# A change to a kernel

A Trainium2 kernel in Tile. Each change is traced through the code before it is run; then its result is given, and at the end why.

## The inputs

From the reference program:

~~~python
D_MODEL = 1024
BATCH = 1
SEQ = 2048
DEPTH = 1
D_MIX = D_MODEL
CONV_CH = D_MIX // 2
CONV_WIDTH = 31
FOX_HEADS = 8
FOX_HEAD_DIM = 64
FOX_WIDTH = FOX_HEADS * FOX_HEAD_DIM
Q_BLOCK = 128
N_MEM = 256
MEM_HEADS = 4
MEM_HEAD_DIM = 128
MEM_INNER = MEM_HEADS * MEM_HEAD_DIM
D_FF = 4 * D_MODEL
EPS = 1e-6
NEG_INF = -1e30
IN_COLS = 2 * CONV_CH + 3 * FOX_WIDTH + FOX_HEADS
kernel_name = "hymba_conformer_fox_sandwich_memory"
_drawn_inputs = setup_inputs
def setup_inputs(seed: int = 0) -> dict:
    key = jax.random.key(seed)
    ks = jax.random.split(key, 24)
    nrm = lambda k, shape, fan_in: jax.random.normal(k, shape, jnp.float32) * (fan_in ** -0.5)
    gain = lambda k, shape: 1.0 + 0.05 * jax.random.normal(k, shape, jnp.float32)
    small = lambda k, shape: 0.02 * jax.random.normal(k, shape, jnp.float32)
    L = DEPTH
    return {
        "x": jax.random.normal(ks[0], (BATCH, SEQ, D_MODEL), jnp.float32),
        "mem": jax.random.normal(ks[1], (BATCH, N_MEM, D_MODEL), jnp.float32),
        "norm_mix_pre": gain(ks[2], (L, D_MODEL)),
        "norm_mix_post": gain(ks[3], (L, D_MODEL)),
        "w_in": nrm(ks[4], (L, D_MODEL, IN_COLS), D_MODEL),
        "b_forget": jax.random.uniform(ks[5], (L, FOX_HEADS), jnp.float32, 1.0, 5.0),
        "conv_w": nrm(ks[6], (L, CONV_WIDTH, CONV_CH), CONV_WIDTH),
        "conv_b": small(ks[7], (L, CONV_CH)),
        "conv_ln_g": gain(ks[8], (L, CONV_CH)),
        "conv_ln_b": small(ks[9], (L, CONV_CH)),
        "w_out": nrm(ks[10], (L, D_MIX, D_MODEL), D_MIX),
        "norm_mem_pre": gain(ks[11], (L, D_MODEL)),
        "norm_mem_post": gain(ks[12], (L, D_MODEL)),
        "norm_memkv": gain(ks[13], (L, D_MODEL)),
        "w_mq": nrm(ks[14], (L, D_MODEL, MEM_INNER), D_MODEL),
        "w_mk": nrm(ks[15], (L, D_MODEL, MEM_INNER), D_MODEL),
        "w_mv": nrm(ks[16], (L, D_MODEL, MEM_INNER), D_MODEL),
        "w_mo": nrm(ks[17], (L, MEM_INNER, D_MODEL), MEM_INNER),
        "norm_mlp_pre": gain(ks[18], (L, D_MODEL)),
        "norm_mlp_post": gain(ks[19], (L, D_MODEL)),
        "w_up": nrm(ks[20], (L, D_MODEL, D_FF), D_MODEL),
        "w_down": nrm(ks[21], (L, D_FF, D_MODEL), D_FF),
    }
def setup_inputs(seed=0):
    import zlib
    import numpy as np
    out = dict(_drawn_inputs(seed))
    spreads = {}
    factors = {'conv_ln_b': 4.148}
    for name, (base, spread) in spreads.items():
        noise = np.random.default_rng([zlib.crc32(name.encode()), seed]).standard_normal(out[name].shape)
        drawn = base * np.exp(spread * noise) if base else spread * noise
        out[name] = __import__('jax').numpy.asarray(drawn.astype(out[name].dtype))
    for name, factor in factors.items():
        out[name] = (out[name] * factor).astype(out[name].dtype)
    return out
~~~

## The kernel

This version passes the check below. Parts that the changes do not touch are left out, as marked.

~~~python
from contextlib import ExitStack, contextmanager
import numpy as np
import concourse.bass as bass
import concourse.tile as tile
from concourse import mybir
from concourse._compat import with_exitstack
from concourse.masks import make_identity
F32 = mybir.dt.float32
F32R = mybir.dt.float32r
AF = mybir.ActivationFunctionType
ALU = mybir.AluOpType
AX = mybir.AxisListType
PSUM = bass.MemoryType.PSUM
DRAM = bass.MemoryType.DRAM
P = 128
S = 2048
D = 1024
KT = D // P
TC = 512
NCH = S // TC
HALF = 1024
NH = 8
DH = 64
CONV = 31
PAD = CONV - 1
CCH = 512
NMEM = 256
MH = 4
DFF = 4096
EPS = 1e-6
NEG = -1e30
# ... lines 32 to 46 stand in the diff
    pinned = False
    def __init__(self, tc, engine):
        self.tc, self.engine = tc, engine
    def __getattr__(self, name):
        op = getattr(self.engine, name)
        def issue(*args, **kw):
            ins = op(*args, **kw)
# ... lines 54 to 57 left out
class Trunk:
    def __init__(self, ctx, tc, ins, out):
# ... lines 60 to 67 left out
        self.sb = pool("sb")
        self.pp = pool("ps", space=PSUM)
        self.dr = pool("dr", space=DRAM)
    def _t(self, pool, shape, dt, tag, bufs, name):
        self.n += 1
        return pool.tile(shape, dt, name=f"{name}_{self.n}", tag=tag, bufs=bufs)
    def tile(self, tag, shape, dt=F32, name="t"):
        return self._t(self.sb, shape, dt, tag, BUFS[tag], name)
    def ps(self, tag, shape=(P, TC)):
        return self._t(self.pp, list(shape), F32, tag, BUFS[tag], tag)
    def st(self, shape, dt=F32, name="st"):
        return self._t(self.sb, shape, dt, "st", 12, name)
    def dram(self, shape, dt=F32, name="d"):
        self.n += 1
        return self.dr.tile(shape, dt, name=f"{name}_{self.n}", tag=f"{name}_{self.n}")
# ... lines 83 to 88 left out
    def load(self, dst, src):
        self.nc.gpsimd.dma_start(dst, src)
    def store(self, dst, src):
        self.nc.sync.dma_start(dst, src)
    def add(self, out, a, b):
        self.v.tensor_tensor(out=out, in0=a, in1=b, op=ALU.add)
    def mul(self, out, a, b):
        self.v.tensor_tensor(out=out, in0=a, in1=b, op=ALU.mult)
    def split(self, hi, lo, x):
        self.a.copy(hi, x)
        self.v.tensor_tensor(out=lo, in0=x, in1=hi.bitcast(F32), op=ALU.subtract)
    def scaled_split(self, hi, lo, x, s):
        self.a.activation(hi, x, AF.Copy, scale=s)
        self.v.scalar_tensor_tensor(
            out=lo, in0=x, scalar=s, in1=hi.bitcast(F32), op0=ALU.mult, op1=ALU.subtract)
    def weight(self, src, shape, into=None, g=MAIN):
        with self.ahead(SCHED["hw"]):
            raw = self.tile("wr", [P] + shape, F32, "wr")
            self.nc.sync.dma_start(raw, src)
            if into is None:
# ... lines 109 to 111 left out
            self.split(hi, lo, raw)
        return hi, lo
    def wtiles(self, src, g=MAIN):
        wh, wl = self.weight(src, [KT, P], g=g)
        return [(wh[:, k], wl[:, k]) for k in range(KT)]
    def mm3(self, ps, lhs, rhs, first=True, last=True):
        mm = self.nc.tensor.matmul
        n = len(lhs)
        for j, ((ah, al), (bh, bl)) in enumerate(zip(lhs, rhs)):
# ... lines 121 to 123 left out
    def square_sum(self, ss, x, first, tag):
# ... lines 125 to 129 left out
        self.add(ss, ss, sq)
    def token_mean(self, ss, mean):
        n = ss.shape[1] // P
        ps = self.ps("stat")
# ... lines 134 to 136 left out
    def token_rstd(self, ss, mean):
        n = ss.shape[1] // P
        r = self.st([P, 4], name="rstd")[:, :n]
        self.a.activation(r, self.token_mean(ss, mean), AF.Sqrt, bias=self.eps, scale=1.0)
        self.v.reciprocal(r, r)
        return r
    def spread(self, r):
        n = r.shape[1]
        ps = self.ps("stat")
        for t in range(n):
            self.nc.tensor.matmul(ps[:, t * P : (t + 1) * P], r[:, t : t + 1].to_broadcast([P, P]), self.ident,
                                  start=True, stop=True)
        return ps[:, : n * P]
    @staticmethod
    def ktiles(hl):
        his, los = hl
        return [(his[k // 4][:, k % 4], los[k // 4][:, k % 4]) for k in range(KT)]
    def pair8(self, w, name, tags):
        ts = [self.tile(tag, [P, 4, w], F32R, name) for tag in tags]
        return ts[0::2], ts[1::2]
# ... lines 157 to 164 stand in the diff
        self.v.memset(self.mean_d, 1.0 / D)
        self.v.memset(self.mean_c, 1.0 / CCH)
        self.eps = ct([P, 1], "eps")
        self.v.memset(self.eps, EPS)
        self.a.activation(self.st([P, 1], name="warm"), self.eps, AF.Sqrt)
        self.g = ct([P, 7, KT], "gains")
        self.cw = ct([P, 4, CONV], "convw")
        self.cvec = ct([P, 3, 4], "cvec")
# ... lines 173 to 183 stand in the diff
        self.d_k = [[self.dram([2, 2, DH, HALF], name="dk") for _ in range(2)] for _ in range(4)]
        self.d_q = [[self.dram([2, 2, DH + 2, TC], name="dq") for _ in range(NCH)] for _ in range(4)]
# ... lines 186 to 191 stand in the diff
        self.d_x1 = [self.dram([P, KT, TC], name="dx1") for _ in range(NCH)]
        self.d_x2 = [self.dram([P, KT, TC], name="dx2") for _ in range(NCH)]
    def setup_late(self):
        nc, i = self.nc, self.i
        self.load(self.cw, i["conv_w"])
        self.load(self.cvec, i["cvec"])
        self.load(self.bf, i["b_forget"])
        z = self.tile("vs", [P, PAD], name="zpad")
        self.v.memset(z, 0.0)
        for t in range(4):
            self.store(self.d_u[t][:, :PAD], z)
        one = self.tile("mu", [NH, 2 * TC], name="one")
        self.v.memset(one, 1.0)
        for h in range(2):
            self.load(self.d_kx[h][:, 2], one[:, :HALF])
        for t in range(4):
            for c in range(NCH):
                self.load(self.d_q[t][c][:, :, DH:].rearrange("e l o t -> (e l) o t"),
                          one[:4].rearrange("p (o t) -> p o t", o=2))
        self.v.memset(self.wf.bitcast(F32), 0.0)
        raw = self.tile("vs", [P, KT, NH], name="wfraw")
        self.load(raw, i["w_f"])
        yield 1
        self.a.copy(self.wf[:, :, 0:NH], raw)
        self.v.tensor_tensor(out=self.wf[:, :, 32 : 32 + NH], in0=raw,
                                in1=self.wf[:, :, 0:NH].bitcast(F32), op=ALU.subtract)
    def mem_load(self):
        m = self.tile("bk", [P, KT, NMEM], name="mem")
        self.load(m, self.i["mem"].rearrange("k p t -> p k t"))
        return m[:, :4], m[:, 4:]
    def x_load(self, c, dma, tag, parts=2):
        xs = [self.tile(tag, [P, 4, TC], name="x") for _ in range(2)]
        n = KT // parts
        for k in range(0, KT, n):
            dma(xs[k // 4][:, k % 4 : k % 4 + n],
                self.i["x"][k : k + n, :, c * TC : (c + 1) * TC].rearrange("k p t -> p k t"))
        return xs
    def normed(self, xs, g, w, stag, out=None, tags=None):
        ss = self.tile(stag, [P, w], name="nss")
        for k in range(KT):
            self.square_sum(ss, xs[k // 4][:, k % 4], k == 0, stag)
# ... lines 233 to 237 left out
        sp = self.halves(out, xs, w, tags) if tags else iter(())
        for k in range(KT):
            x = xs[k // 4][:, k % 4]
            self.v.scalar_tensor_tensor(out=x, in0=x, scalar=g[:, k : k + 1], in1=r,
                                        op0=ALU.mult, op1=ALU.mult)
            if k % 2:
                if k > 1:
                    next(sp, None)
                yield 1.2
        for _ in sp:
            pass
    def halves(self, out, xs, w, tags):
        hl = self.pair8(w, "h", tags)
        out.extend(self.ktiles(hl))
        for k in range(0, KT, 2):
            sl = slice(k % 4, k % 4 + 2)
            self.split(hl[0][k // 4][:, sl], hl[1][k // 4][:, sl], xs[k // 4][:, sl])
            yield 1.2
    def memory(self):
# ... lines 257 to 259 left out
        yield from self.normed(m, self.g[:, 3], NMEM, "bs", mt, ["bu", "bp"] * 2)
        mk = self.tile("bk", [P, MH, 2, NMEM], F32R, name="mk")
        for h in range(MH):
            w = self.wtiles(i["w_mk"][h], SIDE)
            ps = self.ps("pt")
            self.mm3(ps[:, :NMEM], w, mt)
            self.split(mk[:, h, 0], mk[:, h, 1], ps[:, :NMEM])
            yield 2.6
        self.store(self.d_mk, mk.bitcast(F32))
        mv = self.tile("bk", [P, 2, 2, MH * P], F32R, name="mv")
        pss = [self.ps("sc") for _ in range(2)]
        for q in range(4):
            wh, wl = self.weight(i["w_mv"][q], [2, MH * P], g=SIDE)
            for t in range(2):
                sl = slice(t * P, (t + 1) * P)
# ... lines 275 to 281 left out
    def mix_in(self, h, ht, late, after):
# ... lines 283 to 298 left out
        for b in range(2):
            wv = []
            for q in range(2):
                wv.append([self.tile("mu", [P, 4, 256], F32R, name="wv") for _ in range(2)])
                self.weight(i["w_v"][b, q], [4, 256], wv[q])
            wk = [(wv[k // 4][0][:, k % 4], wv[k // 4][1][:, k % 4]) for k in range(KT)]
            for t in range(8):
                sl = slice((t % 4) * P, (t % 4 + 1) * P)
                ps = self.ps("mm")
                self.mm3(ps[:, :256], [(a[:, sl], bb[:, sl]) for a, bb in ht[t // 4]], wk)
                v = self.tile("ms", [P, 4, 2, DH], F32R, name="v")
                pv = ps[:, :256].rearrange("p (h d) -> p h d", d=DH)
# ... lines 311 to 327 left out
            sig = self.tile("ms", [P, TC], name="sig")
# ... lines 329 to 345 left out
            o = self.tile("mu", [P, 2, TC], F32R, name="qk")
# ... lines 347 to 352 left out
    def conv_push(self, c, t):
        box = {}
        def tap(w):
            cw = self.cw[:, t, w : w + 1]
            if w == 0:
                box["u"] = u = self.tile("vs", [P, PAD + TC], name="cu")
                self.load(u, self.d_u[t][:, c * TC : (c + 1) * TC + PAD])
                box["a"] = a = self.tile("vs", [P, TC], name="acc")
                self.v.tensor_scalar(out=a, in0=u[:, :TC], scalar1=cw, scalar2=self.cvec[:, 0, t : t + 1],
                                     op0=ALU.mult, op1=ALU.add)
            else:
                a = box["a"]
                ins = self.v.scalar_tensor_tensor(out=a, in0=box["u"][:, w : w + TC], scalar=cw, in1=a,
                                                  op0=ALU.mult, op1=ALU.add)
                self.tc.keep_in_program_order(ins)
            if w == CONV - 1:
                self.store(self.d_cu[c][:, t], a)
        for w in range(CONV):
            self.bg.append((c, 0.66, lambda w=w: tap(w)))
    def conv_norm(self, a, tag):
        tot = self.tile(tag, [P, TC], name="tot")
        self.add(tot, a[:, 0], a[:, 1])
        self.add(tot, tot, a[:, 2])
        self.add(tot, tot, a[:, 3])
        yield SCHED["y4"]
        mu = self.ps("stat")
        self.nc.tensor.matmul(mu, self.ones[:, 0:1].to_broadcast([P, P]), tot, start=True, stop=True)
        ss = self.tile(tag, [P, TC], name="lss")
        for t in range(4):
            self.v.scalar_tensor_tensor(out=a[:, t], in0=mu, scalar=-1.0 / CCH, in1=a[:, t],
                                        op0=ALU.mult, op1=ALU.add)
# ... lines 384 to 388 left out
        for t in range(4):
            self.mul(a[:, t], a[:, t], r)
            self.a.activation(a[:, t], a[:, t], AF.Silu, bias=self.cvec[:, 2, t : t + 1],
                              scale=self.cvec[:, 1, t : t + 1])
            yield SCHED["y4"]
    def gate(self, h, ht):
        nc = self.nc
        W = HALF
        z, e, u, ln = [self.tile("mu", [NH, W], name="gate") for _ in range(4)]
        for j in range(2):
            ps = self.ps("mm")
            for k in range(KT):
                xh, xl = ht[j][k]
                nc.tensor.matmul(ps[: 32 + NH], self.wf[:, k], xh, start=k == 0, stop=False)
                nc.tensor.matmul(ps[: 32 + NH], self.wf[:, k], xl, start=False, stop=k == KT - 1)
            sl = slice(j * TC, (j + 1) * TC)
            self.a.copy(e[:, sl], ps[32 : 32 + NH])
            self.v.scalar_tensor_tensor(
                out=z[:, sl], in0=ps[:NH], scalar=self.bf, in1=e[:, sl], op0=ALU.add, op1=ALU.add)
            yield 3.5
        self.a.activation(e, z, AF.Abs)
        self.a.activation(e, e, AF.Exp, scale=-1.0)
        self.v.tensor_scalar(out=u, in0=e, scalar1=1.0, scalar2=None, op0=ALU.add)
        self.v.scalar_tensor_tensor(out=e, in0=u, scalar=-1.0, in1=e, op0=ALU.add, op1=ALU.subtract)
        self.a.activation(ln, u, AF.Ln)
        self.v.reciprocal(u, u)
        self.mul(e, e, u)
        self.v.tensor_tensor(out=ln, in0=ln, in1=e, op=ALU.subtract)
        self.v.tensor_scalar(out=z, in0=z, scalar1=0.0, scalar2=None, op0=ALU.min)
        self.v.tensor_tensor(out=ln, in0=ln, in1=z, op=ALU.subtract)
        self.v.tensor_tensor_scan(
            out=u, data0=self.ones[:NH, 0:1].to_broadcast([NH, W]), data1=ln,
            initial=0.0 if h == 0 else self.carry, op0=ALU.mult, op1=ALU.add)
        if h == 0:
            self.a.copy(self.carry, u[:, W - 1 : W])
        self.split(e.bitcast(F32R), z.bitcast(F32R), u)
        self.store(self.d_kx[h][:, 0], e)
        self.store(self.d_kx[h][:, 1], z)
    def attend(self, c):
        nc = self.nc
        peaks, sums = [], []
        for hd in range(NH):
            T = {}
# ... lines 432 to 457 stand in the diff
            yield g, w, slice(g * HALF, g * HALF + w)
    def peaks(self, c, hd, T):
        nc = self.nc
        t, e = hd // 2, hd % 2
        L = TC * (c + 1)
        T["kb"] = kb = self.tile("bk", [P, L], F32R, name="kb")
        for g, w, sl in self.halves_of(L):
            self.load(kb[:DH, sl], self.d_k[t][g][e, 0, :, :w])
# ... lines 466 to 472 stand in the diff
                w = min(TC, Lt - k0)
# ... lines 474 to 485 stand in the diff
                T["v"] = v = self.tile("bk", [P, L // P, P], F32R, name="vv")
                T["q"] = q = self.tile("bu", [P, 2, TC], F32R, name="q")
                for g, w, sl in self.halves_of(L):
                    self.load(ka[:, sl], self.d_k[t][g][e, :, :, :w].rearrange("l d t -> (l d) t"))
                    self.load(v[:, 8 * g : 8 * g + w // P], self.d_v[g][hd, :, : w // P])
                for r in range(2):
# ... lines 492 to 501 stand in the diff
    def values(self, c, hd, T):
        nc = self.nc
        e = hd % 2
# ... lines 505 to 550 stand in the diff
    def residual(self, ys, ss, xs, dst):
        r = self.token_rstd(ss, self.mean_d)
        yield 1.5
        r = self.spread(r)
        yield 1
        for k in range(KT):
            y = ys[k // 2][:, k % 2]
            self.mul(y, y, r)
            self.add(y, y, xs[k // 4][:, k % 4])
# ... lines 560 to 577 stand in the diff
                          self.d_rs[c].rearrange("(t e) n -> e t n", e=2)[e : e + 1, 2 * b : 2 * b + 2]
                          .to_broadcast([DH, 2, TC]))
        yield 1
# ... lines 581 to 593 stand in the diff
            ps = self.ps(g["ps"])
            self.mm3(ps, w, kt)
            self.take_y(ps, ys, f, self.g[:, 1], ss, g["s"])
            yield 5.2
        xs = self.x_load(c, self.load, g["k"])
        yield from self.residual(ys, ss, xs, self.d_x1[c])
        h2 = self.pair8(TC, "h2", [g["k"]] * 4)
        s2 = self.tile(g["s"], [P, TC], name="s2s")
        for k in range(KT):
            x = ys[k // 2][:, k % 2]
            self.scaled_split(h2[0][k // 4][:, k % 4], h2[1][k // 4][:, k % 4], x, self.g[:, 2, k : k + 1])
            self.square_sum(s2, x, k == 0, g["s"])
            yield SCHED["y2"]
        sc = self.token_rstd(s2, self.mean_d)
        self.v.tensor_scalar(out=sc, in0=sc, scalar1=float(P) ** -0.5, scalar2=None, op0=ALU.mult)
        yield from self.cross(c, h2, sc, g)
# ... lines 610 to 622 stand in the diff
            self.split(*q2[f], ps)
            yield 5.2
        mk = self.tile(g["k"], [P, MH, 2, NMEM], F32R, name="mk2")
        self.load(mk, self.d_mk)
        mv = self.tile(g["k"], [P, 2, 2, MH * P], F32R, name="mv2")
        self.load(mv, self.d_mv)
        o2 = [self.tile(g["k"], [P, 2, 2, TC], F32R, name="mo") for _ in range(2)]
        os = []
        pend = None
        for hd in range(MH + 1):
            if hd < MH:
                qh, ql = q2[hd]
                p = self.tile(g["u"], [P, 4, NMEM], name="mp")
                rsum = self.st([P, 4], name="rsum")
                for a in range(2):
                    ps = self.ps(g["ps"])
                    for b in range(2):
                        qsl = slice((2 * a + b) * P, (2 * a + b + 1) * P)
                        self.mm3(ps[:, b * NMEM : (b + 1) * NMEM], [(qh[:, qsl], ql[:, qsl])],
                                 [(mk[:, hd, 0], mk[:, hd, 1])])
                    mx = self.st([P, 2], name="mmx")
                    self.v.tensor_reduce(mx, ps.rearrange("p (b m) -> p b m", b=2), axis=AX.X, op=ALU.max)
                    self.v.scalar_tensor_tensor(out=mx, in0=mx, scalar=-1.0, in1=sc[:, 2 * a : 2 * a + 2],
                                                   op0=ALU.mult, op1=ALU.mult)
                    for b in range(2):
                        t = 2 * a + b
                        self.a.activation(p[:, t], ps[:, b * NMEM : (b + 1) * NMEM], AF.Exp,
                                             bias=mx[:, b : b + 1], scale=sc[:, t : t + 1],
                                             accum_out=rsum[:, t : t + 1])
                    yield 0.7
                self.v.reciprocal(rsum, rsum)
# ... lines 654 to 657 left out
            if pend is not None:
                pp, ph = pend
                pts = []
                for m in range(2):
                    ps = self.ps(g["tp"])
                    for t in range(4):
                        nc.tensor.transpose(ps[:, t * P : (t + 1) * P], pp[:, t, m * P : (m + 1) * P], self.ident)
                    pt = self.tile(g["u2"], [P, 2, TC], F32R, name="mpt")
                    self.split(pt[:, 0], pt[:, 1], ps)
                    pts.append((pt[:, 0], pt[:, 1]))
                    yield 0.6
                ps = self.ps(g["pv"])
                dsl = slice(ph * P, (ph + 1) * P)
                self.mm3(ps, [(mv[:, m, 0, dsl], mv[:, m, 1, dsl]) for m in range(2)], pts)
                o = o2[ph // 2][:, ph % 2]
                self.split(o[:, 0], o[:, 1], ps)
                os.append((o[:, 0], o[:, 1]))
# ... lines 675 to 681 stand in the diff
            self.load(xs[b], self.d_x1[c][:, 4 * b : 4 * b + 4])
        for f2 in range(4):
            wh, wl = self.weight(i["w_mo"][f2], [2, MH, P], g=g)
            for e in range(2):
                f = 2 * f2 + e
                ps = self.ps(g["ps"])
                self.mm3(ps, [(wh[:, e, k], wl[:, e, k]) for k in range(MH)], os)
# ... lines 689 to 702 stand in the diff
        r4 = self.tile("row", [P, 4], name="r2")
# ... lines 704 to 710 stand in the diff
        ht, r4 = self.h3.pop(c)
        ys = [self.tile("mk", [P, 4, TC], name="yacc") for _ in range(2)]
        ssy = r2 = None
        def up(f):
            hid = self.tile("mu", [P, 2, TC], F32R, name="hid")
            w = self.wtiles(i["w_up"][f])
            ps = self.ps("mm")
            self.mm3(ps, w, ht)
            r = self.tile("ms", [P, TC], name="relu")
            self.a.activation(r, ps, AF.Relu)
            self.a.activation(r, r, AF.Square)
            self.split(hid[:, 0], hid[:, 1], r)
# ... lines 723 to 725 left out
        for f in range(5):
            hids.append(up(f))
            next(before, None)
            next(before, None)
            yield 5.2
        for _ in before:
            pass
        for blk in range(nb):
            cur, hids = hids[:4], hids[4:]
            if blk == nb - 1 and c == NCH - 1:
                yield from self.finale(c, cur, ys, r4)
                return
            if blk == nb - 1:
                r2 = self.tile("ms", [P, TC], name="r2b")
                self.a.copy(r2, self.spread(r4))
                ssy = self.tile("ms", [P, TC], name="ssy")
            for o2 in range(4):
                wh, wl = self.weight(i["w_down"][blk, o2], [2, 4, P])
                for e in range(2):
                    o = 2 * o2 + e
                    ps = self.ps("mm")
                    self.mm3(ps, [(wh[:, e, k], wl[:, e, k]) for k in range(4)], cur)
                    y = ys[o // 4][:, o % 4]
                    if blk == 0:
                        self.a.copy(y, ps)
                    else:
                        self.add(y, ps, y)
                    if blk == nb - 1:
                        self.mul(y, y, r2)
                        self.square_sum(ssy, y, o == 0, "ms")
                if blk == nb - 1:
                    for _ in range(3):
                        next(ahead, None)
                yield 5.2
            for f in range(4 * blk + 5, min(4 * blk + 9, DFF // P)):
                hids.append(up(f))
                yield 5.2
        for _ in ahead:
            pass
        self.fin[c] = (ys, ssy)
    def finale(self, c, cur, ys, r4):
        ws = []
        for o2 in range(4):
            w = self.tile("bk", [P, 2, 2, 4, P], F32R, name="wlast")
            ws.append(self.weight(self.i["w_down"][DFF // 512 - 1, o2], [2, 4, P], (w[:, 0], w[:, 1])))
        r2 = self.tile("ms", [P, TC], name="r2b")
# ... lines 772 to 783 stand in the diff
                yield
        prior = iter(())
        for b in range(TC // QB):
            sl = slice(b * QB, (b + 1) * QB)
            ssy = self.tile("ms", [P, QB], name="ssy")
            for o in range(KT):
                wh, wl = ws[o // 2]
                ps = self.ps("mm")[:, :QB]
                self.mm3(ps, [(wh[:, o % 2, k], wl[:, o % 2, k]) for k in range(4)],
                         [(h[:, sl], l[:, sl]) for h, l in cur])
                y = ys[o // 4][:, o % 4, sl]
                self.add(y, ps, y)
                self.mul(y, y, r2[:, sl])
                self.square_sum(ssy, y, o == 0, "ms")
                next(prior, None)
                yield 2.6
            for _ in prior:
                pass
            prior = out(sl, ssy)
        for _ in prior:
            pass
    def mlp_out(self, c):
        nc = self.nc
# ... lines 807 to 824 stand in the diff
            yield 1
    def conv_flush(self, c):
        while self.bg and self.bg[0][0] <= c:
            with self.ahead(-SCHED["hb"]):
                self.bg.pop(0)[2]()
    def background(self, t):
        while self.bg and self.tb < t:
            _, cost, fn = self.bg.pop(0)
            self.tb += cost
            with self.ahead(-SCHED["hb"]):
                fn()
    def steps(self, gen, ahead):
        gen = iter(gen)
        while True:
            p = self.tc.cur_priority
            self.tc.cur_priority = p - int(ahead)
            c = next(gen, 0)
# ... lines 842 to 845 left out
    def drive(self, main, side=(), ratio=1.0, bg=0.0, drain=True):
# ... lines 847 to 850 left out
        for c in main:
            tm += c
            while ts < tm * ratio:
                s = next(side, 0)
                if s is None:
# ... lines 856 to 859 left out
            self.background((tm + ts) * bg)
        for s in side if drain else ():
            if s is None:
                break
            ts += s
            self.background((tm + ts) * bg)
    def run(self):
# ... lines 867 to 873 stand in the diff
        tags = ["mk"] * 4, ["mk", "mk", "bk", "bk"]
        n0 = self.normed(xs, self.g[:, 0], TC, "ms", h[0], tags[0])
        xs = [xs] + [None] * 3
        def norm(c, *to):
            xs[c] = self.x_load(c, nc.sync.dma_start if c == 1 else self.load, "bk")
            yield 1
            yield from self.normed(xs[c], self.g[:, 0], TC, "ms" if c == 1 else "bs", *to)
        def side():
            yield from self.memory()
            yield from norm(2)
            yield from norm(3)
        def halves(c):
            yield from self.halves(h[c], xs[c], TC, tags[c % 2])
        Engine.pinned = True
        late = self.setup_late()
        next(late)
        next(n0)
        n1 = norm(1, h[1], tags[1])
        m0 = self.mix_in(0, h[:2], n1, halves(2))
        next(m0)
        next(n0)
        next(n0)
        next(n0)
        next(m0)
        next(n1)
        self.drive(n0)
        self.drive(late)
        next(n1)
        for _ in range(4):
            next(m0)
        Engine.pinned = False
        self.drive(m0, side(), ratio=SCHED["r0"], bg=SCHED["a0"])
        done = set()
# ... lines 907 to 916 stand in the diff
            while c not in done:
                next(side, None)
            yield from self.mlp_prep(c)
        m1 = self.mix_in(1, h[2:], halves(3), prep(0))
        self.drive(m1, side, ratio=SCHED["a1"], bg=SCHED["b1"], drain=False)
        self.drive(self.mlp(0, (), prep(1)), side, ratio=SCHED["m0"], bg=SCHED["bm"], drain=False)
        self.drive(self.mlp(1, self.mlp_out(0), prep(2)), side, ratio=SCHED["m1"], bg=SCHED["bm"], drain=False)
# ... lines 924 to 926 left out
def trunk_kernel(ctx: ExitStack, tc: tile.TileContext, *args):
    ins = dict(zip(_NAMES, args))
# ... lines 929 to 931 left out
def _layout(a):
# ... lines 933 to 938 left out
    L = {}
    L["x"] = f["x"].T.reshape(KT, P, S)
    L["mem"] = f["mem"].T.reshape(KT, P, NMEM)
    L["gains"] = np.stack([vec(f[n]) for n in (
        "norm_mix_pre", "norm_mix_post", "norm_mem_pre", "norm_memkv", "norm_mem_post",
        "norm_mlp_pre", "norm_mlp_post")], axis=1)
# ... lines 945 to 947 left out
    L["w_f"] = w[:, 2560:].reshape(KT, P, NH).transpose(1, 0, 2)
    L["b_forget"] = f["b_forget"].reshape(NH, 1)
    L["conv_w"] = f["conv_w"].reshape(CONV, 4, P).transpose(2, 1, 0)
    L["cvec"] = np.stack([vec(f[n]) for n in ("conv_b", "conv_ln_g", "conv_ln_b")], axis=1)
# ... lines 952 to 959 left out
def kernel(**inputs):
    import concourse.bacc as bacc
    from concourse.bass_utils import run_bass_kernel_spmd
    nc = bacc.Bacc("TRN2", target_bir_lowering=False, num_devices=1)
    arrays, args = {}, []
    for name, a in _layout(inputs).items():
        arrays[f"in_{name}_dram"] = a
        args.append(nc.dram_tensor(f"in_{name}_dram", a.shape, mybir.dt.from_np(a.dtype), kind="ExternalInput").ap())
    args.append(nc.dram_tensor("out_0_dram", (KT, P, S), F32, kind="ExternalOutput").ap())
# ... lines 969 to 973 left out
~~~

## The check

Each version is built for the chip and then run in the instruction-level simulator with its race detector on. The run must end, and the outputs must be finite and agree with the reference within bounds. A version can fail by a data race, a semaphore race, a deadlock, NaN or inf, wrong values, a read of memory that it has not written, or a refusal by the build. The simulator fills memory that was never written with NaN and refuses most reads of bytes that still belong to an earlier tile. Tile gives a tile its slot at its first write; tiles of one tag take their slots in the order in which the code first writes them, while other ready work may be reordered; a deadlock over slots is found when the kernel is built. The race detector takes semaphore waits and drains, with what follows from them, as order. Queue order serves between TensorE's matmuls and transposes, except in the row-tile case below; on another engine it does not order a compute instruction's write after an earlier compute instruction's read, whatever the distance. It also counts as data races, when nothing orders them, two engines on one PSUM bank and 32-partition quadrant, reads included; two matmuls from different row tiles of one tiling mode into one bank and quadrant; and two Pool instructions in which different Q7 cores both read or both write the same 16 partitions, the cores being counted from each operand's start partition. A wait on an engine's compute instruction covers its earlier compute instructions. Most reads of SBUF or PSUM bytes last written under another tensor's name are refused, padding included.

## Change 1, to the kernel above

~~~diff
--- before.py
+++ after.py
@@ -32,15 +32,14 @@
 QB = 256
 BUFS = {
     "wr": 2, "wh": 2, "wl": 2, "xh": 1, "xl": 1,
-    "mk": 6, "bk": 7,
-    "mu": 5, "bu": 2, "bp": 2,
-    "ms": 4, "bs": 3, "bq": 2, "ba": 2, "vs": 3,
+    "mk": 6, "bk": 6,
+    "mu": 5, "bu": 2, "bp": 4,
+    "ms": 3, "bs": 3, "bq": 2, "ba": 2, "vs": 3, "xr": 2,
     "row": 2,
     "mm": 2, "sc": 2, "pt": 2, "o": 1, "stat": 1,
 }
 MAIN = dict(k="mk", u="mu", u2="mu", s="ms", ps="mm", tp="mm", pv="mm", w=("wh", "wl"))
-SIDE = dict(k="bk", u="bu", u2="bp", s="bs", ps="sc", tp="pt", pv="o", w=("xh", "xl"))
-FIRST = dict(SIDE, rb="bu", y1="bp", q1=("bq", "ba"))
+SIDE = dict(k="bk", u="bp", u2="bp", s="bs", ps="sc", tp="pt", pv="o", w=("xh", "xl"))
 SCHED = dict(hw=135, hb=117, hs=62.8, hm=39.2, r0=0.243, a0=0.35, a1=1.16, b1=0.186, m0=0.85, m1=0.986, m2=1.12,
            bm=0.161, y1=3.05, y2=2.3, y3=2.97, y4=1.95)
 class Engine:
@@ -157,8 +156,11 @@
     def setup(self):
         nc, i = self.nc, self.i
         ct = lambda shape, name, dt=F32: self.cpool.tile(shape, dt, name=name)
-        self.ident = ct([P, P], "ident")
-        make_identity(nc, self.ident)
+        self.identr = ct([P, P], "identr", F32R)
+        self.ident = self.identr.bitcast(F32)
+        tmp = self.tile("ba", [P, P], name="itmp")
+        make_identity(nc, tmp)
+        self.a.copy(self.identr, tmp)
         self.ones = ct([P, 1], "ones")
         self.v.memset(self.ones, 1.0)
         self.mean_d, self.mean_c = ct([P, 1], "mean_d"), ct([P, 1], "mean_c")
@@ -173,11 +175,18 @@
         self.bf = ct([NH, 1], "bf")
         self.wf = ct([P, KT, 32 + NH], "wf", F32R)
         self.carry = ct([NH, 1], "carry")
-        self.mask = ct([P, TC], "mask")
+        self.onesr = ct([P, P], "onesr", F32R)
+        self.v.memset(self.onesr.bitcast(F32), 1.0)
+        self.mask = ct([P, P], "mask")
         nc.gpsimd.memset(self.mask, 0.0)
-        nc.gpsimd.affine_select(out=self.mask[:, TC - P :], in_=self.mask[:, TC - P :], pattern=[[-1, P]],
+        nc.gpsimd.affine_select(out=self.mask, in_=self.mask, pattern=[[-1, P]],
                                 compare_op=ALU.is_ge, fill=NEG, base=0, channel_multiplier=1)
-        self.rs = {c: ct([P, NH, 4], f"rs{c}") for c in range(NCH)}
+        self.maskr = ct([P, P], "maskr", F32R)
+        tmp = self.tile("ba", [P, P], name="mtmp")
+        nc.gpsimd.memset(tmp, 0.0)
+        nc.gpsimd.affine_select(out=tmp, in_=tmp, pattern=[[1, P]], compare_op=ALU.is_ge, fill=NEG, base=0,
+                                channel_multiplier=-1)
+        self.a.copy(self.maskr, tmp)
         self.d_u = [self.dram([P, PAD + S], name="du") for _ in range(4)]
         self.d_cu = [self.dram([P, 4, TC], name="dcu") for _ in range(NCH)]
         self.d_att = [self.dram([4, P, TC], name="datt") for _ in range(NCH)]
@@ -186,6 +195,7 @@
         self.d_kx = [self.dram([NH, 3, HALF], name="dkx") for _ in range(2)]
         self.d_m = [[self.dram([4, P], name="dm") for _ in range(NH)] for _ in range(NCH)]
         self.d_v = [self.dram([NH, P, 8, P], name="dv") for _ in range(2)]
+        self.d_sum = [self.dram([NH, TC], name="dsum") for _ in range(NCH)]
         self.d_rs = [self.dram([NH, TC], name="drs") for _ in range(NCH)]
         self.d_mk = self.dram([P, MH, 2, NMEM], name="dmk")
         self.d_mv = self.dram([P, 2, 2, MH * P], name="dmv")
@@ -432,26 +442,20 @@
             peaks.append(self.peaks(c, hd, T))
             sums.append(self.values(c, hd, T))
         n = 4 * (c + 1)
-        def chain(gens):
-            for g in gens:
-                yield from g
-        p1, p2 = chain(peaks), chain(sums)
-        for _ in range(n + 4):
-            cost = next(p1, None)
-            if cost is not None:
+        yield from peaks[0]
+        for hd in range(NH):
+            nxt = peaks[hd + 1] if hd + 1 < NH else iter(())
+            for step, cost in enumerate(sums[hd]):
                 yield cost
-        for cost in p2:
-            yield cost
-            cost = next(p1, None)
-            if cost is not None:
-                yield cost
-        flat = self.rs[c].rearrange("p a b -> p (a b)")
-        self.v.reciprocal(flat, flat)
-        ps = self.ps("stat")
-        nc.tensor.transpose(ps[:32, :P], flat, self.ident)
-        rt = self.tile("bs", [32, P], name="rt")
-        self.a.copy(rt, ps[:32, :P])
-        self.store(self.d_rs[c].rearrange("a (b c) -> (a b) c", c=P), rt)
+                for _ in range(2 if step >= n // 4 else 0):
+                    cost = next(nxt, None)
+                    if cost is not None:
+                        yield cost
+            yield from nxt
+        rt = self.tile("bs", [P, NH * 4], name="rt")
+        self.load(rt, self.d_sum[c].rearrange("a (b c) -> (a b) c", c=NH * 4))
+        self.v.reciprocal(rt, rt)
+        self.store(self.d_rs[c].rearrange("a (b c) -> (a b) c", c=NH * 4), rt)
     def halves_of(self, L):
         for g in range((L + HALF - 1) // HALF):
             w = min(HALF, L - g * HALF)
@@ -466,7 +470,8 @@
             self.load(kb[DH : DH + 3, sl], self.d_kx[g][hd, :, :w])
         q1 = self.tile("bq", [P, TC], F32R, name="q1")
         self.load(q1[: DH + 2], self.d_q[t][c][e, 0])
-        mx = self.st([P, 4, 4], name="mx")
+        mx = self.st([P, 4, 5], name="mx")
+        self.v.memset(mx, -3e38)
         for t4 in range(4):
             Lt = c * TC + (t4 + 1) * P
             for n, k0 in enumerate(range(0, Lt, TC)):
@@ -474,12 +479,13 @@
                 ps = self.ps("sc")
                 nc.tensor.matmul(ps[:, :w], q1[: DH + 2, t4 * P : (t4 + 1) * P], kb[: DH + 2, k0 : k0 + w],
                                  start=True, stop=True)
-                if k0 + w == Lt:
+                d = w - P if k0 + w == Lt else w
+                if d:
+                    self.v.tensor_reduce(mx[:, t4, n : n + 1], ps[:, :d], axis=AX.X, op=ALU.max)
+                if d < w:
                     self.v.tensor_tensor_reduce(
-                        out=ps[:, :w], in0=ps[:, :w], in1=self.mask[:, TC - w :], op0=ALU.add, op1=ALU.max,
-                        scale=1.0, scalar=-3e38, accum_out=mx[:, t4, n : n + 1])
-                else:
-                    self.v.tensor_reduce(mx[:, t4, n : n + 1], ps, axis=AX.X, op=ALU.max)
+                        out=ps[:, d:w], in0=ps[:, d:w], in1=self.mask, op0=ALU.add, op1=ALU.max,
+                        scale=1.0, scalar=-3e38, accum_out=mx[:, t4, 4:5])
                 yield 0.23 * w / TC
             if t4 == 1:
                 T["ka"] = ka = self.tile("bk", [P, L], F32R, name="ka")
@@ -492,10 +498,10 @@
                     self.load(q[r * DH : (r + 1) * DH, 0], self.d_q[t][c][e, 0, :DH])
                 self.load(q[: DH + 2, 1], self.d_q[t][c][e, 1])
         nm = self.st([P, 4], name="nm")
-        self.v.tensor_reduce(nm, mx[:, :, : c + 1], axis=AX.X, op=ALU.max, negate=True)
+        self.v.tensor_reduce(nm, mx, axis=AX.X, op=ALU.max, negate=True)
         ps = self.ps("stat")
         nc.tensor.transpose(ps[:4, :P], nm, self.ident)
-        mr = self.tile("row", [4, P], F32R, name="mr")
+        mr = self.tile("bs", [4, P], F32R, name="mr")
         self.a.copy(mr, ps[:4, :P])
         self.store(self.d_m[c][hd], mr.bitcast(F32))
         self.load(T["q"][DH + 2 : DH + 3, 1], self.d_m[c][hd].rearrange("a b -> (a b)")[None])
@@ -505,46 +511,50 @@
         ka, kb, v, q = T["ka"], T["kb"], T["v"], T["q"]
         nk = 4 * (c + 1)
         o = self.ps("o")
-        acc = None
-        prev = None
-        for j in range(nk + 1):
-            cur = None
-            if j < nk:
-                q0 = max(j - 4 * c, 0) * P
-                js = slice(j * P, (j + 1) * P)
-                ps = self.ps("pt")
-                nc.tensor.matmul(ps[:, q0:], ka[:, js], q[:, 0, q0:], start=True, stop=False)
-                nc.tensor.matmul(ps[:, q0:], kb[: DH + 3, js], q[: DH + 3, 1, q0:], start=False, stop=True)
-                p = self.tile("ba" if j == 0 else "bs", [P, TC], name="p")
-                self.a.activation(p[:, q0:], ps[:, q0:], AF.Exp)
-                if j >= 4 * c:
-                    dg = p[:, q0 : q0 + P]
-                    nc.gpsimd.affine_select(out=dg, in_=dg, pattern=[[1, P]], compare_op=ALU.is_ge, fill=0.0,
-                                            base=0, channel_multiplier=-1)
-                pp = self.tile("bp", [P, 2, TC], F32R, name="pp")
-                self.split(pp[:, 0, q0:], pp[:, 1, q0:], p[:, q0:])
-                if j == 0:
-                    acc = p
-                else:
-                    nc.gpsimd.tensor_tensor(out=acc[:, q0:], in0=acc[:, q0:], in1=p[:, q0:], op=ALU.add)
-                cur = (j, q0, pp)
-            if prev is not None:
-                k, z, pp = prev
-                for l in range(2):
-                    nc.tensor.matmul(o[:, z:], v[:, k], pp[:, l, z:], start=k == 0 and l == 0,
-                                     stop=k == nk - 1 and l == 1)
-            prev = cur
-            if j < nk:
-                yield 0.9 * (TC - q0) / TC
-        ps = self.ps("stat")
-        for t in range(4):
-            nc.tensor.matmul(ps[:, t : t + 1], acc[:, t * P : (t + 1) * P], self.ones, start=True, stop=True)
-        self.a.copy(self.rs[c][:, hd], ps[:, :4])
+        acc = self.tile("ba", [P, TC], name="acc")
+        queue = []
+        def product():
+            k, z, pp = queue.pop(0)
+            for l in range(2):
+                nc.tensor.matmul(o[:, z:], v[:, k], pp[:, l, z:], start=k == 0 and l == 0,
+                                 stop=k == nk - 1 and l == 1)
+        for j in range(nk):
+            q0 = max(j - 4 * c, 0) * P
+            js = slice(j * P, (j + 1) * P)
+            diag = j >= 4 * c
+            ps = self.ps("pt")
+            nc.tensor.matmul(ps[:, q0:], ka[:, js], q[:, 0, q0:], start=True, stop=False)
+            nc.tensor.matmul(ps[:, q0:], kb[: DH + 3, js], q[: DH + 3, 1, q0:], start=False, stop=not diag)
+            if diag:
+                nc.tensor.matmul(ps[:, q0 : q0 + P], self.identr, self.maskr, start=False, stop=True)
+            pp = self.tile("bp", [P, 2, TC], F32R, name="pp")
+            self.a.activation(pp[:, 0, q0:], ps[:, q0:], AF.Exp)
+            self.a.activation(ps[:, q0:], ps[:, q0:], AF.Exp)
+            self.v.tensor_tensor(out=pp[:, 1, q0:], in0=ps[:, q0:], in1=pp[:, 0, q0:].bitcast(F32),
+                                 op=ALU.subtract)
+            if j == 0:
+                self.v.tensor_copy(acc, ps)
+            else:
+                self.add(acc[:, q0:], ps[:, q0:], acc[:, q0:])
+            queue.append((j, q0, pp))
+            if len(queue) > 2:
+                product()
+            yield 0.9 * (TC - q0) / TC
+        while queue:
+            product()
+        sp = self.tile("bp", [P, 2, TC], F32R, name="sp")
+        self.split(sp[:, 0], sp[:, 1], acc)
         tmp = self.tile("bs", [P, TC], name="otmp")
         mine, other = slice(e * DH, (e + 1) * DH), slice((1 - e) * DH, (2 - e) * DH)
         self.a.copy(tmp[mine], o[other])
         self.add(tmp[mine], o[mine], tmp[mine])
         self.store(self.d_att[c][hd // 2, mine], tmp[mine])
+        ps = self.ps("stat")
+        for l in range(2):
+            nc.tensor.matmul(ps, self.onesr, sp[:, l], start=l == 0, stop=l == 1)
+        row = self.tile("bs", [1, TC], name="srow")
+        self.a.copy(row, ps[:1])
+        self.store(self.d_sum[c][hd : hd + 1], row)
     def take_y(self, ps, ys, f, g, ss, tag):
         self.a.activation(ys[f // 2][:, f % 2], ps, AF.Copy, scale=g[:, f : f + 1])
         self.square_sum(ss, ps, f == 0, tag)
@@ -560,18 +570,16 @@
             if k % 2:
                 self.store(dst[:, k - 1 : k + 1], ys[k // 2])
             yield SCHED["y1"]
-    def pairs(self, g, role, name):
-        if role in g and role != "k":
-            return [self.tile(g[role], [P, 2, TC], name=name) for _ in range(2)]
-        y = self.tile(g["k"], [P, 4, TC], name=name)
-        return [y[:, 0:2], y[:, 2:4]]
+    def pairs(self, tag, n, name, dt=F32):
+        return [self.tile(tag, [P, 2, TC], dt, name=name) for _ in range(n)]
     def mix_out(self, c, g):
         nc, i = self.nc, self.i
         cu = self.tile(g["k"], [P, 4, TC], name="cu")
         self.load(cu, self.d_cu[c])
-        at = self.tile(g["k"], [P, 4, TC], name="at")
-        self.load(at, self.d_att[c].rearrange("t p n -> p t n"))
-        rb = self.pairs(g, "rb", "rb")
+        at = self.pairs("bp", 2, "at")
+        for b in range(2):
+            self.load(at[b], self.d_att[c][2 * b : 2 * b + 2].rearrange("t p n -> p t n"))
+        rb = self.pairs("bu", 2, "rb")
         for e in range(2):
             for b in range(2):
                 self.load(rb[b][e * DH : (e + 1) * DH],
@@ -581,13 +589,14 @@
         yield from self.conv_norm(cu, g["s"])
         hl = self.pair8(TC, "cat", [g["k"]] * 4)
         for b in range(2):
-            if b == 1:
-                for k in range(2):
-                    self.mul(at[:, 2 * k : 2 * k + 2], at[:, 2 * k : 2 * k + 2], rb[k])
-            self.split(hl[0][b], hl[1][b], (cu, at)[b])
+            for k in range(2):
+                sl = slice(2 * k, 2 * k + 2)
+                if b == 1:
+                    self.mul(at[k], at[k], rb[k])
+                self.split(hl[0][b][:, sl], hl[1][b][:, sl], at[k] if b else cu[:, sl])
             yield SCHED["y3"]
         kt = self.ktiles(hl)
-        ys = self.pairs(g, "k", "y") + self.pairs(g, "y1", "y")
+        ys = self.pairs("bp", 4, "y")
         ss = self.tile(g["s"], [P, TC], name="ss")
         for f in range(KT):
             w = self.wtiles(i["w_out"][f], g)
@@ -610,13 +619,9 @@
     def cross(self, c, h2, sc, g):
         nc, i = self.nc, self.i
         kt = self.ktiles(h2)
-        q2 = []
+        q2 = [[q[:, 0], q[:, 1]] for q in self.pairs("bu", 2, "mq", F32R)]
+        q2 += [[self.tile(t, [P, TC], F32R, name="mq") for t in ("bq", "ba")] for _ in range(2)]
         for f in range(MH):
-            if f == 2 and "q1" in g:
-                q2 += [[self.tile(t, [P, TC], F32R, name="mq") for t in g["q1"]] for _ in range(2)]
-            elif f % 2 == 0:
-                mq = self.tile(g["k"], [P, 2, 2, TC], F32R, name="mq")
-                q2 += [[mq[:, h, 0], mq[:, h, 1]] for h in range(2)]
             w = self.wtiles(i["w_mq"][f], g)
             ps = self.ps(g["ps"])
             self.mm3(ps, w, kt)
@@ -675,7 +680,7 @@
                 yield 1.5
             if hd < MH:
                 pend = (p, hd)
-        ys = self.pairs(g, "k", "y2") + self.pairs(g, "y1", "y2")
+        ys = self.pairs("bp", 4, "y2")
         ss = self.tile(g["s"], [P, TC], name="ss2")
         xs = [self.tile(g["k"], [P, 4, TC], name="x1") for _ in range(2)]
         for b in range(2):
@@ -689,14 +694,13 @@
                 self.take_y(ps, ys, f, self.g[:, 4], ss, g["s"])
                 yield 2.6
         yield from self.residual(ys, ss, xs, self.d_x2[c])
-        self.x2[c] = ys
     def mlp_prep(self, c):
         nc = self.nc
-        xs = self.x2[c]
         hl = self.pair8(TC, "h3", ["mk"] * 4)
         ss = self.tile("ms", [P, TC], name="ss3")
+        fetch = self.x2_fetch(c)
         for k in range(KT):
-            x = xs[k // 2][:, k % 2]
+            x = fetch(k)
             self.scaled_split(hl[0][k // 4][:, k % 4], hl[1][k // 4][:, k % 4], x, self.g[:, 5, k : k + 1])
             self.square_sum(ss, x, k == 0, "ms")
             yield 1.3
@@ -704,7 +708,17 @@
         self.v.tensor_scalar(out=r4, in0=self.token_mean(ss, self.mean_d), scalar1=EPS, scalar2=None, op0=ALU.add)
         self.v.reciprocal(r4, r4)
         self.h3[c] = (self.ktiles(hl), r4)
-        self.kept = self.x2.pop(c)
+    def x2_fetch(self, c, sl=slice(0, TC)):
+        xs = []
+        def load(k):
+            xs.append(self.tile("xr", [P, sl.stop - sl.start], name="x2r"))
+            self.load(xs[k], self.d_x2[c][:, k, sl])
+        load(0)
+        def fetch(k):
+            if k + 1 < KT:
+                load(k + 1)
+            return xs[k]
+        return fetch
     def mlp(self, c, before=(), ahead=()):
         nc, i = self.nc, self.i
         before, ahead = iter(before), iter(ahead)
@@ -772,12 +786,14 @@
         self.a.copy(r2, self.spread(r4))
         def out(sl, ssy):
             r = self.spread(self.token_rstd(ssy, self.mean_d))
+            fetch = self.x2_fetch(c, sl)
             yield
             for f in range(KT):
+                x = fetch(f)
                 y = ys[f // 4][:, f % 4, sl]
                 self.v.scalar_tensor_tensor(out=y, in0=y, scalar=self.g[:, 6, f : f + 1], in1=r,
                                             op0=ALU.mult, op1=ALU.mult)
-                self.add(y, y, self.kept[f // 2][:, f % 2, sl])
+                self.add(y, y, x)
                 if f % 2:
                     dst = self.out[f - 1 : f + 1, :, c * TC + sl.start : c * TC + sl.stop]
                     self.store(dst.rearrange("k p t -> p k t"), ys[f // 4][:, f % 4 - 1 : f % 4 + 1, sl])
@@ -807,18 +823,13 @@
         ys, ssy = self.fin.pop(c)
         r = self.spread(self.token_rstd(ssy, self.mean_d))
         yield 1
-        xs = []
-        def fetch(f):
-            xs.append(self.tile("ms", [P, TC], name="x2r"))
-            self.load(xs[f], self.d_x2[c][:, f])
-        fetch(0)
+        fetch = self.x2_fetch(c)
         for f in range(KT):
-            if f + 1 < KT:
-                fetch(f + 1)
+            x = fetch(f)
             y = ys[f // 4][:, f % 4]
             self.v.scalar_tensor_tensor(out=y, in0=y, scalar=self.g[:, 6, f : f + 1], in1=r,
                                            op0=ALU.mult, op1=ALU.mult)
-            self.add(y, y, xs[f])
+            self.add(y, y, x)
             if f % 2:
                 self.store(self.out[f - 1 : f + 1, :, c * TC : (c + 1) * TC].rearrange("k p t -> p k t"),
                            ys[f // 4][:, f % 4 - 1 : f % 4 + 1])
@@ -867,7 +878,7 @@
         nc = self.nc
         self.bg = []
         self.setup()
-        self.h3, self.x2, self.fin = {}, {}, {}
+        self.h3, self.fin = {}, {}
         xs = self.x_load(0, nc.sync.dma_start, "mk", 4)
         nc.sync.dma_start(self.g, self.i["gains"])
         h = [[] for _ in range(NCH)]
@@ -907,10 +918,8 @@
         def tail():
             for c in range(NCH):
                 yield from self.attend(c)
-                while self.x2:
-                    yield None
                 self.conv_flush(c)
-                yield from self.mix_out(c, FIRST if c == 0 else SIDE)
+                yield from self.mix_out(c, SIDE)
                 done.add(c)
         side = tail()
         def prep(c):
~~~

### Trace

1. Hunks in order.
- BUFS/SIDE: `bk` 7→6, `bp` 2→4, `ms` 4→3, new `xr` 2. SIDE's `u` moves to `bp`; FIRST is gone.
- setup: `identr` (F32R) with `ident` as its bitcast, `onesr`, `mask` [P,P], `maskr`; `rs` is gone and `d_sum` is new.
- attend: heads in sequence, with row sums through `d_sum`.
- peaks: `mx` [P,4,5] with a memset, diagonal handled apart, `mr` on `bs`.
- values: mask by matmul, exp twice, `acc` on Vector, products queued.
- pairs/mix_out/cross: `at`, `ys` on `bp`, `rb` and `q2` on `bu`, and `q2` also on `bq`/`ba`.
- mlp_prep, finale, mlp_out: `x2_fetch` through `xr`.
- tail: no `yield None`.

2. Space. Slots: `bk` −8 KiB, `bp` +8, `ms` −2, `xr` +4. Constants: `onesr` +512 B, `maskr` +512, `mask` −1536, `rs` −512. `row` falls from 512 B to 16 B per slot before padding, and `st` grows by at most 32 B × 12. The net growth is about 1 KiB or less. The total cannot be formed.

3. Constants. `make_identity(nc, tmp)` writes a `ba` tile, then `self.a.copy(self.identr, tmp)` fills every byte. `ident` is the same tensor bitcast, so no foreign name is read. The `maskr` select keeps column − partition ≥ 0 and fills −1e30 elsewhere. Scores in `pt` have keys on partitions, so key > query is masked. In the identity product 0 × −1e30 is −0, which is finite.

4. Diagonal matmul. At c=0, j=1, q0=128: two matmuls write columns 128:512, the first with start, then `self.identr, self.maskr` adds into 128:256. Start clears the bits for the bank and the following writes accumulate. Do columns 256:512, whose last matmul has stop=False, read badly? On the chip, the Trainium skill's PSUM page gives `last_mm` no effect, and the unstopped columns hold the full sum. K is 128, 67, 128, and a 67-row operand spans more than 64 rows, so no smaller row tile appears.

5. Exp. ACT writes `pp[:, 0, q0:]` from `ps`, then rewrites `ps` in place. This is a write after a read on one engine. Tile records the overlap on the tile and sets the wait; `gate` has the same form, with `u` made from `e` and then `e` rewritten on Vector. Vector then reads one PSUM operand and one SBUF operand in both the subtract and the add, which is legal. `tensor_copy(acc, ps)` at j=0 has q0=0 for every c, so all 512 columns of `acc` are written.

6. `bp` in values. At the append of j=2 three `pp` tiles are queued and `product()` takes the first; j=3 takes slot four and j=4 reuses j=0's. `sp` comes after the queue is empty. The `o` group starts at k=0, l=0 over all columns, and last trips narrow z to 384.

7. Row sums. `onesr` × `sp` hi and lo gives column sums on each partition, and row 0 goes to `d_sum[c][hd]`. Eight heads fill [8,512]; the rearrange with c=32 gives 128×32, and the same view goes back to `d_rs`. All bytes are written before the load, whose DRAM dependency Tile tracks.

8. peaks. c=0, t4=0: w=128, d=0, so only the masked reduce into entry 4. c=0, t4=3: d=384 into entry 0, and 128 into entry 4. c=3, t4=3: n=0..3 and entry 4. Unfilled entries hold −3e38 from the memset, so the final reduce reads nothing unwritten.

9. `bk`=6 in attend. values(hd) holds `kb`, `ka`, `vv`; peaks(hd+1) takes three more; peaks(hd+2) starts only after values(hd) is issued. `yield from nxt` completes T before values(hd+1). During m1, h[3] also holds two `bk`. Then a next-head tile waits, but values(hd) needs nothing from it and frees three.

10. `bk` in mix_out with h[3] resident leaves four. `cu` 1 plus the b=0 halves is 3; after b=0 `cu` is dead, so b=1 fits in 4. `xs` waits for the eight projections. `h2` (4) follows the residual. `mk2`, `mv2`, `o2`×2 make 4 after `h2`; the later `xs` replaces `mk2` and `mv2`. In m0, h[1] 2 + xs[2] 2 + xs[3] 2 = 6 fits.

11. `bp` in cross. At hd=1: p0, p1 and two `mpt` = 4. p2 reuses p0 after its transposes. `ys` (4) is dead after `h2`, and `y2` comes after the last product. `q2`: two `bu`, two `bq`, two `ba`, matching the counts.

12. `xr`. `fetch(k)` loads k+1 into the slot of k−1, whose reads are already issued. mlp_out drains before `ahead` starts, and finale drains `prior` before the next `out`. `residual` stores all eight rows of `d_x2` before `done.add(c)`, and `prep` waits for `done`.

13. `ms`=3. In a last MLP block `r2` and `ssy` are live, `ahead` writes `ss3`, and at k=1 `square_sum(ss, x, ...,"ms")` wants a scratch tile; its body is partly left out, but the final `self.add(ss, ss, sq)` and the tag argument point to one. That is four wanted against three. Is it a cycle? `r2`'s last reader is `self.mul(y, y, r2)` at o=7. It needs its weights, an `mm` bank freed by an earlier `add`, and y; none takes an `ms` slot. Ready work may pass the blocked square, so `r2` drains and its slot then serves every scratch tile in turn. This stalls without closing a loop. It holds unless `keep_in_program_order` on conv taps binds the muls behind the blocked add; its body is not printed.

14. Other `ms` users. finale at o=0: `r2`, old `ssy`, new `ssy`; at o=1 the old one was already read by `token_rstd`, so three suffice. mix_in's `ms` tiles beside `ss3` or `nss` lie partly in lines left out.

15. Side running ahead. Without `yield None`, could attend(2) be traced before mix_in(1) stores `d_k[..][1]`? m1 costs about 215 to 225, and times 1.16 about 260. attend(0) is about 22, mix_out(0) about 200, attend(1) about 59, so attend(2) starts past 280 even before mix_out(1), itself about 200. `prep(0)` forces only c=0. The order holds.

16. Weighing. Values, reads, PSUM sharing and operand legality close. The riskiest access is the prep's `ms` scratch tile beside `r2`, `ssy` and `ss3`; the independent `self.mul(y, y, r2)` lets a slot free up. The remaining doubt is a slot deadlock at build through unprinted `ms` users or the ordering hook. The forecast is a pass.

Verdict before the run: it passes the check (chance of passing: 73 in 100).

### Result

The version passed the check.

## Why change 1 passed

A near version deadlocked:

~~~text
DeadlockException: Deadlock detected!
Tile q1_2249_12288 (needed by I-12289, InstDMACopy from kernel.py::89) is waiting for a slot of tag 'bq' of pool 'sb' (bufs=2); all of that tag's slots are held by q1_2112_11661, q1_2179_11960.
Tile wh_2151_11827 (needed by I-11829, InstTensorCopy from kernel.py::52) is waiting for a slot of tag 'wh' of pool 'sb' (bufs=2); all of that tag's slots are held by wh_2096_11575, wh_2124_11702.
Tile sq_1976_11065 (needed by I-11066, InstActivation from kernel.py::52) is waiting for a slot of tag 'ms' of pool 'sb' (bufs=4); all of that tag's slots are held by ss3_1972_11053, ssy_1961_11008, x2r_1974_11056, x2r_1975_11061.
[cut]
~~~

From that version to this one (the hunks that bear on the fault; 4 others are left out):

~~~diff
--- before.py
+++ after.py
@@ -35,5 +35,5 @@
     "mk": 6, "bk": 6,
     "mu": 5, "bu": 2, "bp": 4,
-    "ms": 4, "bs": 3, "bq": 2, "ba": 2, "vs": 3,
+    "ms": 3, "bs": 3, "bq": 2, "ba": 2, "vs": 3, "xr": 2,
     "row": 2,
     "mm": 2, "sc": 2, "pt": 2, "o": 1, "stat": 1,
@@ -710,5 +712,5 @@
         xs = []
         def load(k):
-            xs.append(self.tile("ms", [P, sl.stop - sl.start], name="x2r"))
+            xs.append(self.tile("xr", [P, sl.stop - sl.start], name="x2r"))
             self.load(xs[k], self.d_x2[c][:, k, sl])
         load(0)
~~~

The place most likely to break is scratch space in the last MLP block, while `mlp_prep` is traced between the `w_down` steps. The line that keeps it right is `xs.append(self.tile("xr", ...))`, with `"ms": 3` and `"xr": 2`.

In the near version the fetched rows came from `ms`. Its message says `sq_1976` waits while `ms` is held by `ss3_1972`, `ssy_1961`, `x2r_1974` and `x2r_1975`. By the numbering these two are likely rows 1 and 2: row 0 would be 1973, and `fetch(1)` loads row 2 before the square of row 1. `r2b` is not a holder, so its muls had run. Row 1 stays held by its own square, which needs `sq_1976`; row 2 waits for work behind that; `ss3` needs the square. `ssy` still needs later scratch tiles, which the same-tag order likely puts behind `sq_1976`. The `bq` and `wh` waits are likely consequences.

Now the rows cannot take an `ms` slot. `r2`, `ssy` and `ss3` fill three; `r2` drains and leaves one rolling slot for scratch. The deciding rule is that tags are served in first-write order from fixed slots. It belongs to Tile's build: the check section states the order, and the message shows the fixed slots and their holders. A build deadlock yields no program for a chip.

The trace in hindsight. The deciding step is 13: it counted `r2`, `ssy`, `ss3` and scratch as "four wanted against three" and found that `r2` can drain past the blocked square. The near version's list supports this, since `r2b` is absent from it. Step 12 covers the two `xr` slots. 

Step 13 left `keep_in_program_order` and the body of `square_sum` open. Step 14 left part of the `ms` users in `mix_in` open. The pass settles that neither deadlocks in this build. Step 15's "about 215 to 225" rests on left-out `mix_in` yields and is an estimate. Step 2 formed no total; the build settles that it fits. Step 13 did not say why the prep's fetched rows cannot share `ms` with its scratch tiles at four slots, which is what the near version shows.

To carry over. When prefetched tiles and scratch tiles serve the same loop, count the long-lived holders of the tag plus the prefetch depth, and check whether a prefetch written first can take the last slot that the scratch tile needs to release it.
